# A change to a kernel

A Trainium2 kernel in raw Bass for eight cores. Each change is traced through the code before it is run; then its result is given, and at the end why.

## The inputs

From the reference program:

~~~python
D_MODEL = 1024
BATCH = 8
SEQ = 2048
DEPTH = 1
D_CONF = D_MODEL // 2
D_SC = D_MODEL // 2
GROUP = 128
CONF_KERNEL = 31
SC_KERNEL = 3
N_BRANCH = 2
D_FF = int(math.ceil(8 * D_MODEL / 3 / 256) * 256)
D_IN = 2 * D_CONF + 3 * D_SC + N_BRANCH * D_MODEL
RMS_EPS = 1e-6
LN_EPS = 1e-5
kernel_name = "hybrid_conformer_shortconv_gated_adaln_block"
def setup_inputs(seed: int = 0) -> dict:
    key = jax.random.key(seed)
    ks = jax.random.split(key, 24)
    L, D = DEPTH, D_MODEL
    n = lambda k, shape, s: (jax.random.normal(k, shape, jnp.float32) * s)
    return {
        "x": n(ks[0], (BATCH, SEQ, D), 1.0),
        "c": n(ks[1], (BATCH, D), 1.0),
        "w_ada": n(ks[2], (L, D, 6 * D), 0.3 * D ** -0.5),
        "b_ada": n(ks[3], (L, 6 * D), 0.02),
        "norm1_g": 1.0 + n(ks[4], (L, D), 0.02),
        "w_in": n(ks[5], (L, D, D_IN), D ** -0.5),
        "b_glu": n(ks[6], (L, 2 * D_CONF), 0.02),
        "conf_dw_w": n(ks[7], (L, CONF_KERNEL, D_CONF), CONF_KERNEL ** -0.5),
        "conf_dw_b": n(ks[8], (L, D_CONF), 0.02),
        "conf_ln_g": 1.0 + n(ks[9], (L, D_CONF), 0.02),
        "conf_ln_b": n(ks[10], (L, D_CONF), 0.02),
        "conf_w_out": n(ks[11], (L, D_CONF, D), D_CONF ** -0.5),
        "conf_b_out": n(ks[12], (L, D), 0.02),
        "sc_dw_w": n(ks[13], (L, SC_KERNEL, D_SC), SC_KERNEL ** -0.5),
        "sc_w_out": n(ks[14], (L, D_SC, D), D_SC ** -0.5),
        "b_gate": n(ks[15], (L, N_BRANCH * D), 0.02),
        "w_o": n(ks[16], (L, D, D), D ** -0.5),
        "norm2_g": 1.0 + n(ks[17], (L, D), 0.02),
        "w_gu": n(ks[18], (L, D, 2 * D_FF), D ** -0.5),
        "w_down": n(ks[19], (L, D_FF, D), D_FF ** -0.5),
        "final_g": 1.0 + n(ks[20], (D,), 0.02),
    }
~~~

## The kernel

This version passes the check below. Parts that the changes do not touch are left out, as marked.

~~~python
from contextlib import ExitStack
import numpy as np
import concourse.bass as bass
import concourse.mybir as mybir
from concourse.bass_utils import run_bass_kernel_spmd
F32 = mybir.dt.float32
BF16 = mybir.dt.bfloat16
ALU = mybir.AluOpType
AF = mybir.ActivationFunctionType
NCORES = 8
S = 2048
TU = 512
# ... lines 13 to 17 left out
NH = (512, 384)
NP = 11
TCUT = ((0, 6), (6, 9), (9, 10), (10, 11))
CHAIN = ((0, 1, 2, 3, 4, 5, 6, 7), (1, 0, 3, 2, 5, 4, 7, 6), (0, 1, 2, 3, 4, 5, 6, 7), (1, 0, 3, 2, 5, 4, 7, 6), (0, 1, 2, 3, 4, 5, 6, 7))
# ... lines 22 to 24 left out
O_XS, O_H, O_VEC, O_CST, O_MOD, O_GM, O_BP, M = 0, 65536, 98304, 99344, 100176, 100368, 100432, 100480
# ... lines 26 to 32 left out
O_CVP, O_GCS, O_ACC = M + 16384, M + 32896, M + 36992
O_MIX, O_GSB, O_GY = M + 16384, M + 57472, M + 105728
O_AB, O_SG, O_OT, O_OT3 = M + 16384, M + 81920, M + 102400, 0
O_N2, O_N2SQ, O_SUMB = M + 94208, M + 86016, M + 61440
O_HW = O_H + 10240
# ... lines 38 to 44 stand in the diff
NWR, NOT, NOTB = 4, 4, 6
class Book:
    def __init__(self):
        self.known, self.noted, self.count = {}, {}, {}
    def again(self):
# ... lines 50 to 54 left out
    def at(self, *key):
        return self.known[key] if self.known else ("mm", 0)
# ... lines 57 to 59 left out
    def wait_ge(self, sem, n):
        if self.had.get(sem, 0) < n:
            self.had[sem] = n
            self.e.wait_ge(self.sems[sem], n)
def _order():
# ... lines 65 to 67 left out
    def step():
        if pend:
            s.append(pend.pop(0))
    def flush():
        while pend:
# ... lines 73 to 75 left out
    def ln(r):
        pend.extend([("ln_a", r), ("ln_b", r)] + [("ln_s", j, r) for j in range(4)])
# ... lines 78 to 83 left out
    def sc(j, r, hook=()):
        s.append(("sc_g", j, r))
        s.extend(hook)
# ... lines 87 to 94 left out
    def bg_start():
        s.append(("bg_c",))
        for _ in range(NRING):
            bg_dma()
    def bg_step():
        if bg["dot"] < NBG:
# ... lines 101 to 103 left out
            if bg["dot"] == NBG:
                s.append(("bg_end",))
                s.extend([("xr", r) for r in range(2)])
# ... lines 107 to 165 left out
    def next_load():
        n = place["n"]
        if n < len(loads) - 4:
            s.append(("load",) + loads[n] + ("CDAB"[n % 4],))
        if n == len(loads) - 5:
            s.extend([("load",) + loads[n + 1 + i] + ("H%d" % i,) for i in range(4)])
        place["n"] += 1
    def gu(j, r):
        s.append(("gu", j, r))
    def wo(r, after):
# ... lines 176 to 181 left out
        for (i, (m, rr)) in enumerate(o):
            s.append(("wo", m, rr))
            if r > 0:
                s.extend([("pr2", q, r - 1) for q in ({0: (0,), 1: (1,), 2: (2, 3)} if r == 1 else {q: (q,) for q in range(4)}).get(i, ())])
            if rr == 3 and m in (3, 7):
                next_load()
# ... lines 188 to 190 left out
    def appliers(kind, r):
        left = [(kind, r, k) for k in range(KD)]
        def one():
            if left:
                s.append(left.pop(0))
        return left, one
    def pipeline(units, sq, st, ap):
# ... lines 198 to 200 left out
        s.extend([(st, 0), (sq, 1)])
        for r in range(2, NR):
            left, one = appliers(ap, r - 2)
            units(r, one)
            while left:
# ... lines 206 to 208 left out
            s.extend([(st, r - 1), (sq, r)])
    pipeline(wo, "sq2", "st2", "h2")
    def sums(h, q):
        return [("ss", h, q, i) for i in range(4)]
    def pairs(h, c):
        return [("tt", h, c, i) for i in range(4)]
    def group(h, q):
        s.append(("dga", h, q))
        if q < 3:
            s.extend(sums(h, q + 1))
        s.append(("dgb", h, q))
        s.extend([("sqf", 2 * h + 1, 2 * q + 1), ("sqf", 2 * h + 1, 2 * q), ("sqf", 2 * h, 2 * q), ("sqf", 2 * h, 2 * q + 1)])
    def ffn(h, rest):
        todo, gsum = [], []
        tsum = [("ht", h, x, i) for x in range(4) for i in range(2)]
        def tick(j, r):
            if j == 0 and h == 1:
                s.append(("stf", r - 2))
            elif rest:
                s.append(rest.pop(0))
                if h == 0 and j < 3 and s[-1][2] in (1, 2, 3, 4) and s[-1][1] == 2:
                    s.append(("pr2", s[-1][2] - 1, 3))
                if s[-1][0] == "h2" and s[-1][2] == 7:
# ... lines 232 to 273 stand in the diff
    for q in range(4):
        group(0, q)
        next_load()
        next_load()
# ... lines 278 to 281 left out
    for m in range(KD):
        s.extend([("dt", m), ("sqf", 4, m)])
        if m < 2:
            s.append(("stf", 3 - m))
        elif m == 2:
            s.extend([("sm", 0), ("sm", 1)])
        else:
            s.append(("sm", m - 1))
        for _ in range(3 if m else 0):
            if rest:
                s.append(rest.pop(0))
    s.append(("sm", KD - 1))
    s.append(("stf", 4))
    s.extend([("out", 4, k) for k in range(KD)])
    return s
ORDER = _order()
SLOT_OF = {(t[1], t[2]): t[3] for t in ORDER if t[0] == "load"}
SLOT_OF.update({("w8", 0): "A", ("w8", 1): "B", ("w8", 2): "E"})
LOAD_AFTER = {
    ("w8", 3): [("ua", 1, 3)], ("w8", 4): [("ua", 3, 3)], ("w8", 5): [("sc_b", 2, 3)],
    ("w8", 6): [("sc_b", 3, 3)], ("w8", 7): [("gb", 1, 3)], ("w8", 8): [("gb", 3, 3)], ("w8", 9): [("gb", 5, 3)],
# ... lines 303 to 310 stand in the diff
    if _s[0] == "H":
        LOAD_AFTER[_k, _i] = [("gv", 21, 3)]
    else:
        _all = [t[1:] for t in ORDER if t[0] == "load" and t[3] == _s]
        LOAD_AFTER[_k, _i] = [LAST_USE[_all[_all.index((_k, _i, _s)) - 1][:2]]]
SC_SLOT = "EAB"
SC_W8 = (2, 3, 4)
SEMS = (
# ... lines 319 to 323 left out
    "zeroed", "csilu", "setup", "square_a", "square_d", "rstd", "xhat", "dot", "modul", "h_act", "h_dve", "h_pool",
    "sigm", "u_out", "stap", "conv_act", "conv_bf", "ln_act", "ln_dve", "s_out", "gcopy", "sc_dve", "sc_act",
    "d_sp0", "d_sp2", "d_sp3", "d_bk", "h_sum", "g_sum", "g_copy", "g_part", "d_back0", "d_back1", "t_out", "s_sum", "first_a", "part",
    "gate_sig", "gate_dve", "mix_out", "bg_silu", "bg_dve", "x_out", "norm_dve", "silu_g", "ff_out", "o_tile",
)
def emit(book):
# ... lines 330 to 336 left out
    w_d = {"w8": din("w8", [22, 128, 4096]), "w4": din("w4", [2, 128, 4096]), "wd": din("wd", [8, 128, 2816])}
    w_d.update({"w8b": w_d["w8"], "wdb": w_d["wd"]})
# ... lines 339 to 342 left out
    with ExitStack() as st:
# ... lines 344 to 358 left out
        mod, gm, bp1 = f32ap(O_MOD, 48), f32ap(O_GM, 16), f32ap(O_BP, 8)
# ... lines 360 to 376 left out
        rstdn, tmpn = ring32(O_N2, 2), ring32(O_N2 + 4096, 2)
# ... lines 378 to 380 left out
        tsum = [[bfap(o, NP * NH[h]).rearrange("p (j t) -> p j t", t=NH[h]) for o in O_T[h]] for h in range(2)]
        wsum = [[[bfap(o, NP * 128) for o in b] for b in O_S4[h]] for h in range(2)]
        htile = [[bfap(o + x * 4096, 4 * TU) for x in range(4)] for o in O_GT]
        gtile = [[[bfap(o + b * 4096 + i * 1024, 512) for i in range(4)] for b in range(2)] for o in O_GS]
        gm1, gu2, gy2, gc22 = ring32(O_GX, 4)
# ... lines 386 to 389 left out
        sg, otile = ring32(O_SG, 2), ring32(O_OT, NOT)
# ... lines 391 to 393 left out
        def hk(k, r):
            return hbuf[:, ((r // 2) * KD + k) * 2 * TU + (r % 2) * TU:((r // 2) * KD + k) * 2 * TU + (r % 2 + 1) * TU]
        def xk(k, r):
            if r > 1:
                return xhalf[:, k, (r - 2) * TU:(r - 1) * TU]
            return xs[:, (r * KD + k) * TU:(r * KD + k + 1) * TU]
        def xf(k, f):
            c0, n = PIECES[f]
            return xk(k, f) if f < 2 else xhalf[:, k, c0 - 2 * TU:c0 - 2 * TU + n]
# ... lines 403 to 406 left out
        def ff(j, r):
# ... lines 408 to 411 left out
            return hbuf[:, (h * KD + kh * 4) * 2 * TU:(h * KD + kh * 4 + 4) * 2 * TU].rearrange("p (k t) -> p k t", t=2 * TU)[
                :, :, nh * TU:(nh + 1) * TU]
        def gkey(h, j):
            return ("w8", "w8b")[h], 11 + j // 2
# ... lines 416 to 421 stand in the diff
            return slot[SLOT_OF[("wd", "wdb")[h], m]][:, kh * NP * 128:(kh + 1) * NP * 128]
        at = book.at
        def sig_of(sem, *keys):
            book.note(sem, 1, keys)
            return sems[sem], 1
# ... lines 427 to 432 left out
        def _(e):
# ... lines 434 to 448 left out
            def group(out, pairs, *keys):
                n = len(pairs)
                for i, (lt, rh) in enumerate(pairs):
# ... lines 452 to 456 left out
            def w8(s, blk, r):
                return [(slot[s][:, kt * 512 + blk * 128: kt * 512 + (blk + 1) * 128], hk(kt, r)) for kt in range(KD)]
            def w8_half(s, blk, r):
                c = (blk // 2) * 2048 + (blk % 2) * 128
                return [(slot[s][:, c + kt * 256:c + kt * 256 + 128], hk(kt, r)) for kt in range(KD)]
# ... lines 462 to 467 left out
            def stream(k, r):
                w.wait_ge(*at("h1", r, k))
                w.wait_ge(*at("w8h", 0, k // 4))
                for blk in range(4):
# ... lines 472 to 474 left out
                    mm = e.matmul(out, lhsT=lt, rhs=hk(k, r), start=(k == 0), stop=(k == KD - 1))
# ... lines 476 to 528 left out
            def sc_part(kind, q, j, r):
                n = j * 3 + q
                w.wait_ge(*at("w8", SC_W8[n // 4]))
                wait_h(r)
                group(next_bank((kind, j, r)), w8(SC_SLOT[n // 4], n % 4, r), (kind, j, r))
            def gate(m, r):
                i = 5 + m // 2
                s, blk = SLOT_OF["w8", i], (m % 2) * 2
                w.wait_ge(*at("w8", i))
                wait_h(r)
                group(next_bank(("ga", m, r)), w8(s, blk, r), ("ga", m, r))
# ... lines 540 to 545 left out
                group(next_bank(("gb", m, r)), w8(s, blk + 1, r), ("gb", m, r))
# ... lines 547 to 552 left out
            def wo(m, r):
                out = next_bank(("wo", m, r))
                w.wait_ge(*at("w8", 9 + m // 4))
# ... lines 556 to 569 left out
            def gu(j, r):
                key = ("w8" if r < 2 else "w8b", 11 + j // 2)
                s, blk = SLOT_OF[key], (j % 2) * 2
                w.wait_ge(*at(*key))
                wait_h(r, "h2")
                group(gu_bank(("gg", j, r), 13), w8(s, blk, r), ("gg", j, r))
                clock["t"] += 8
                group(gu_bank(("gv", j, r), 15), w8(s, blk + 1, r), ("gv", j, r))
                clock["t"] += 8
            def quarter(h, j, i, out, lhs, rhs, start=True):
                for p in range(4):
                    mm = e.matmul(out, lhsT=lhs[:, p, :], rhs=rhs[:, p, :], start=(start and p == 0), stop=(p == 3),
                                  skip_group_check=not start)
                clock["t"] += 4
                mm.then_inc(*done(("gm", h, j, i)))
            def wait_sums(h, j, i, x):
                w.wait_ge(*at("gs", h, j, i))
# ... lines 587 to 593 stand in the diff
                quarter(h, j, 0, gu_bank(("gA", h, j), 60), gpart(h, j, 0, 0), hpart(h, 0, 0))
                out = gu_bank(("gB", h, j), 11)
# ... lines 596 to 602 stand in the diff
                out = gu_bank(("gC", h, j), 38)
# ... lines 604 to 610 stand in the diff
                w.wait_ge(*at("gm1", h, j))
                quarter(h, j, 5, bank[in_bank["gA", h, j]], gpart(h, j, 0, 1), hpart(h, 1, 0), False)
            def seven_d(h, j):
                for part in range(2):
                    w.wait_ge(*at("ht", h, 3, part))
                w.wait_ge(*at("gc22", h, j))
                quarter(h, j, 6, bank[in_bank["gC", h, j]], gpart(h, j, 1, 1), as4(htile[h][3], TU), False)
# ... lines 618 to 631 left out
            def pair_a(h, q):
                s1, s2, s3, s4 = wsum[h][q % 2]
                t1, t2, t3 = tsum[h]
# ... lines 635 to 637 left out
                for j in range(20):
                    for nh in range(2):
                        w.wait_ge(*at("ff", j, 2 * h + nh))
                w.wait_ge(*at("ff", 20, 2 * h))
                w.wait_ge(*at("ff", 20, 2 * h + 1))
# ... lines 643 to 645 left out
                product(h, q, 1, out, s2, t2, True, 2)
                product(h, q, 2, pair_bank(("dd", h, q)), s1, t1, True, 0)
                out = pair_bank(("dc", h, q))
                w.wait_ge(*at("ss", h, q, 3))
                product(h, q, 3, out, s3, t3, True, 1)
            def pair_b(h, q):
                s4 = wsum[h][q % 2][3]
                w.wait_ge(*at("u2", h, q))
                w.wait_ge(*at("ff", 21, 2 * h + 1))
                product(h, q, 4, bank[in_bank["db", h, q]], s4, fpair(h, 1, 1, 0, NP), True)
# ... lines 656 to 659 left out
            def down(m):
                out = next_bank(("dt", m))
                w.wait_ge(*at("wdb", m))
                group(out[:, 0:256], [(wpart(1, m, kh)[:, p * 128:(p + 1) * 128], ff(2 * p + kh, 3)[:, 256:512])
# ... lines 664 to 722 left out
        def _(e):
# ... lines 724 to 731 left out
            def rstd1(r):
# ... lines 733 to 736 left out
                e.activation(out=rs1[r % 2], in_=psum("st1", r), func=AF.Ln, bias=vcol(C_EPSR)).then_inc(
                    *sig_of("rstd", ("lnv1", r), ("freed", "st1", r)))
                w.wait_ge(*at("lnv1", r))
                e.activation(out=rs1[r % 2], in_=rs1[r % 2], func=AF.Exp, scale=-0.5).then_inc(*sig_of("rstd", ("rs1", r)))
            def h1_tile(k, r):
# ... lines 742 to 744 left out
                e.activation(out=hk(k, r), in_=xstk(k, r), func=AF.Identity, bias=mod[:, k:k + 1], scale=gm[:, k:k + 1]).then_inc(
                    *sig_of("h_act", ("h1", r, k)))
            def gains(k):
                w.wait_ge(*at("gb1"))
                w.wait_ge(*at("dot_sc", k))
                e.activation(out=gm[:, k:k + 1], in_=mod[:, 8 + k:9 + k], func=AF.Identity, bias=gb1[:, k:k + 1]).then_inc(
                    *sig_of("modul", ("gm1", k)))
                w.wait_ge(*at("dot_sh", k))
                e.activation(out=mod[:, k:k + 1], in_=mod[:, k:k + 1], func=AF.Identity, bias=vcol(C_BADA + k)).then_inc(
# ... lines 754 to 772 left out
            def glu(j, r):
# ... lines 774 to 779 left out
                e.activation(out=sig[i], in_=psum("ub", j, r), func=AF.Sigmoid, bias=vcol(C_BGLU + 4 + j)).then_inc(
                    *sig_of("sigm", ("sig", j, r), ("freed", "ub", j, r)))
            def conv(j, r):
# ... lines 783 to 788 left out
                e.activation(out=c32[:, j * TU:(j + 1) * TU], in_=psum("cv", j, r), func=AF.Identity, bias=vcol(C_DWB + j)).then_inc(
                    *sig_of("conv_act", ("c32", j, r)))
                e.activation(out=csq[:, j * TU:(j + 1) * TU], in_=psum("cv", j, r), func=AF.Square, bias=vcol(C_DWB + j)).then_inc(
                    *sig_of("conv_act", ("csq", j, r), ("freed", "cv", j, r)))
            def ln_a(r):
# ... lines 794 to 796 left out
                e.activation(out=mean_sb, in_=psum("mu", r), func=AF.Identity).then_inc(
                    *sig_of("ln_act", ("mean", r), ("freed", "mu", r)))
            def ln_b(r):
                w.wait_ge(*at("var", r))
                e.activation(out=sqv2, in_=sqv2, func=AF.Ln, bias=vcol(C_EPSL)).then_inc(*sig_of("ln_act", ("lnv", r)))
# ... lines 802 to 804 left out
                e.activation(out=rstd2, in_=sqv2, func=AF.Exp, scale=-0.5).then_inc(*sig_of("ln_act", ("rstd2", r)))
            def ln_s(j, r):
# ... lines 807 to 810 left out
                e.activation(out=tile(sbuf_s, j, r), in_=t1[j % 2], func=AF.Silu, bias=vcol(C_LNB + j), scale=vcol(C_LNG + j)).then_inc(
                    *sig_of("s_out", ("s", j, r)))
            def sc_g(j, r):
# ... lines 814 to 822 left out
                e.activation(out=gcs[i], in_=psum("sc_g", j, r), func=AF.Identity).then_inc(
                    *sig_of("gcopy", ("gcs", j, r), ("freed", "sc_g", j, r)))
            def sc_v(j, r):
# ... lines 826 to 830 left out
                e.activation(out=acc[i], in_=cvp[j % 2][:, r * TU + 2: r * TU + 2 + TU], func=AF.Identity,
                             scale=vcol(C_SCW + j * 3 + 2)).then_inc(*sig_of("sc_act", ("acc0", j, r)))
# ... lines 833 to 835 left out
            def gate(m, r):
# ... lines 837 to 842 left out
                e.activation(out=gsb[0], in_=psum("ga", m, r), func=AF.Sigmoid, bias=vcol(C_BGATE + m)).then_inc(
                    *sig_of("gate_sig", ("sga", m, r), ("freed", "ga", m, r)))
                w.wait_ge(*at("mm_gb", m, r))
                if n > 0:
                    w.wait_ge(*at("mix", (n - 1) // NR, (n - 1) % NR))
                e.activation(out=gsb[1], in_=psum("gb", m, r), func=AF.Sigmoid, bias=vcol(C_BGATE + 8 + m)).then_inc(
                    *sig_of("gate_sig", ("sgb", m, r), ("freed", "gb", m, r)))
            def squares(name, x_key, mm_old, r):
                for k in range(KD):
# ... lines 852 to 854 left out
                    e.activation(out=sq2[k], in_=xk(k, r), func=AF.Square).then_inc(*sig_of("square_a", (name, r, k)))
            def rstd_n(name, r, old):
                w.wait_ge(*at("mm_" + name, r))
                if old:
                    w.wait_ge(*at(*old))
                e.activation(out=rstdn[r % 2], in_=psum(name, r), func=AF.Ln, bias=vcol(C_EPSR)).then_inc(
                    *sig_of("rstd", ("lnv" + name, r), ("freed", name, r)))
# ... lines 862 to 873 stand in the diff
                w.wait_ge(*at("mm_gg", j, r))
                if i in old_ff:
                    w.wait_ge(*at("ff", *old_ff[i]))
                old_ff[i] = (j, r)
                if r == 2 and j == 0:
                    w.wait_ge(*at("xdn", 7, 0))
                e.activation(out=sg[i], in_=psum("gg", j, r), func=AF.Silu).then_inc(
# ... lines 881 to 888 stand in the diff
            def seven_silu(h, j):
                for nh, src in ((0, psum("gA", h, j)), (1, gy2)):
                    r = 2 * h + nh
                    i = n_gu["i"] % 2
                    n_gu["i"] += 1
                    w.wait_ge(*(at("c12", h, j) if nh else at("mm_gm", h, j, 5)))
                    if i in old_ff:
                        w.wait_ge(*at("ff", *old_ff[i]))
                    old_ff[i] = (j, r)
                    e.activation(out=sg[i], in_=src, func=AF.Silu).then_inc(
                        *sig_of("silu_g", ("sg", j, r), *([] if nh else [("freed", "gA", h, j)])))
            def pair_copy(h, q):
                w.wait_ge(*at("mm_dg", h, q, 0))
                w.wait_ge(*(at("u2", h, q - 1) if q else at("mod2")))
                e.activation(out=m1t[h], in_=psum("da", h, q)[:, 0:NH[h]], func=AF.Identity).then_inc(*sig_of("first_a", ("m1", h, q)))
            def square_f(f, k):
# ... lines 905 to 923 left out
                if f == 4:
                    w.wait_ge(*at("sqf", f, k))
                    e.activation(out=xf(k, f), in_=xf(k, f), func=AF.Identity, scale=vcol(C_GF + k)).then_inc(*sig_of("gained", ("xg", k)))
            def rstd_f(f):
                n = PIECES[f][1]
                to = rstdn[f % 2][:, 0:n]
# ... lines 930 to 932 left out
                else:
                    w.wait_ge(*at("xn", f + 2, 7))
                e.activation(out=to, in_=psum("stf", f)[:, 0:n], func=AF.Ln, bias=vcol(C_EPSR)).then_inc(
                    *sig_of("rstd", ("lnvstf", f), ("freed", "stf", f)))
                w.wait_ge(*at("lnvstf", f))
                e.activation(out=to, in_=to, func=AF.Exp, scale=-0.5).then_inc(*sig_of("rstd", ("rsstf", f)))
# ... lines 939 to 943 left out
            for t in ORDER:
# ... lines 945 to 995 left out
        def _(e):
# ... lines 997 to 999 left out
            def sq1_tile(k, r):
# ... lines 1001 to 1003 left out
                e.tensor_tensor(out=sq1[r // 2][k], in0=xstk(k, r), in1=xstk(k, r), op=ALU.mult).then_inc(*sig_of("square_d", ("sq1", r, k)))
            def dot_pair(k):
# ... lines 1006 to 1011 left out
                e.scalar_tensor_tensor(out=junk[1], in0=wada[i][:, 1024:2048], scalar=vcol(C_G1 + k), in1=cact, op0=ALU.mult, op1=ALU.mult,
                                       accum_out=mod[:, 8 + k:9 + k]).then_inc(*sig_of("dot", ("dot_sc", k)))
                w.wait_ge(*at("wada", k, 0))
                e.scalar_tensor_tensor(out=junk[0], in0=wada[i][:, 0:1024], scalar=1.0, in1=cact, op0=ALU.mult, op1=ALU.mult,
                                       accum_out=mod[:, k:k + 1]).then_inc(*sig_of("dot", ("dot_sh", k)))
            def xhat(k, r):
# ... lines 1018 to 1020 left out
                e.tensor_tensor(out=xstk(k, r), in0=xstk(k, r), in1=rs1[r % 2], op=ALU.mult).then_inc(*sig_of("xhat", ("xhat", r, k)))
            def h1_tile(k, r):
# ... lines 1023 to 1025 left out
                e.tensor_scalar(out=hk(k, r), in0=xstk(k, r), scalar1=gm[:, k:k + 1], scalar2=mod[:, k:k + 1],
                                op0=ALU.mult, op1=ALU.add).then_inc(*sig_of("h_dve", ("h1", r, k)))
            def build_stap():
# ... lines 1029 to 1033 left out
                e.tensor_tensor(out=o3, in0=i3, in1=w3, op=ALU.mult).then_inc(*sig_of("stap", ("stap",)))
            def opening():
                e.memset(mod, 0.0).then_inc(*sig_of("setup", ("mod0",)))
                w.wait_ge(*at("vecs"))
                e.tensor_scalar(out=bp1, in0=vecs[:, C_BADA + 8:C_BADA + 16], scalar1=1.0, scalar2=None, op0=ALU.add).then_inc(
                    *sig_of("setup", ("bp1",)))
                w.wait_ge(*at("bp1"))
                e.tensor_tensor(out=gb1, in0=bp1, in1=vecs[:, C_G1:C_G1 + 8], op=ALU.mult).then_inc(*sig_of("setup", ("gb1",)))
# ... lines 1042 to 1054 left out
            def glu(j, r):
# ... lines 1056 to 1059 left out
                e.scalar_tensor_tensor(out=upad[:, j * UW + 32 + r * TU: j * UW + 32 + (r + 1) * TU], in0=psum("ua", j, r),
                                       scalar=vcol(C_BGLU + j), in1=sig[i], op0=ALU.add, op1=ALU.mult).then_inc(
                    *sig_of("u_out", ("u", j, r), ("freed", "ua", j, r)))
            def conv(j, r):
# ... lines 1064 to 1071 left out
                e.tensor_tensor(out=cbf[:, i * TU:(i + 1) * TU], in0=c32[:, (j - 1) * TU:j * TU], in1=c32[:, j * TU:(j + 1) * TU],
                                op=ALU.add).then_inc(*sig_of("conv_bf", ("cbf", i, r)))
                w.wait_ge(*at("csq", j, r))
                lo = csq[:, (j - 1) * TU:j * TU]
                e.tensor_tensor(out=lo, in0=lo, in1=csq[:, j * TU:(j + 1) * TU], op=ALU.add).then_inc(*sig_of("conv_bf", ("csq2", i, r)))
            def pair_sq2(i, r):
                w.wait_ge(*at("sq2", r, 2 * i + 1))
                e.tensor_tensor(out=sq2[2 * i], in0=sq2[2 * i], in1=sq2[2 * i + 1], op=ALU.add).then_inc(*sig_of("square_d", ("pr2", i, r)))
            def ln_a(r):
# ... lines 1081 to 1083 left out
                e.scalar_tensor_tensor(out=sqv2, in0=mean_sb, scalar=-1.0, in1=mean_sb, op0=ALU.mult, op1=ALU.mult).then_inc(
# ... lines 1085 to 1087 left out
                e.tensor_tensor(out=sqv2, in0=psum("m2", r), in1=sqv2, op=ALU.add).then_inc(
                    *sig_of("ln_dve", ("var", r), ("freed", "m2", r)))
            def ln_s(j, r):
# ... lines 1091 to 1099 left out
                e.tensor_tensor(out=t1[i], in0=t1[i], in1=rstd2, op=ALU.mult).then_inc(*sig_of("ln_dve", ("t1b", j, r)))
            def sc_v(j, r):
# ... lines 1102 to 1112 left out
                e.tensor_tensor(out=cv[:, 2 + r * TU: 2 + (r + 1) * TU], in0=psum("sc_v", j, r), in1=gcs[i], op=ALU.mult).then_inc(
                    *sig_of("sc_dve", ("cv_in", j, r), ("freed", "sc_v", j, r)))
            def sc_b(j, r):
# ... lines 1116 to 1118 left out
                e.scalar_tensor_tensor(out=acc[i], in0=cv[:, r * TU + 1: r * TU + 1 + TU], scalar=vcol(C_SCW + j * 3 + 1), in1=acc[i],
                                       op0=ALU.mult, op1=ALU.add).then_inc(*sig_of("sc_dve", ("acc1", j, r)))
                w.wait_ge(*at("acc1", j, r))
                e.scalar_tensor_tensor(out=acc[i], in0=cv[:, r * TU: r * TU + TU], scalar=vcol(C_SCW + j * 3), in1=acc[i],
                                       op0=ALU.mult, op1=ALU.add).then_inc(*sig_of("sc_dve", ("acc2", j, r)))
                w.wait_ge(*at("acc2", j, r))
                w.wait_ge(*at("mm_sc_b", j, r))
                e.tensor_tensor(out=tile(vbuf, j, r), in0=psum("sc_b", j, r), in1=acc[i], op=ALU.mult).then_inc(
                    *sig_of("sc_dve", ("v", j, r), ("freed", "sc_b", j, r)))
            def bg_dot(c):
# ... lines 1129 to 1133 left out
                e.scalar_tensor_tensor(out=junkG, in0=ringG[i], scalar=1.0, in1=cactG, op0=ALU.mult, op1=ALU.mult,
                                       accum_out=mod[:, 16 + c:17 + c]).then_inc(*sig_of("bg_dve", ("bg_dot", c)))
            def bg_end():
                w.wait_ge(*at("bg_dot", NBG - 1))
                e.tensor_tensor(out=mod[:, 16:48], in0=mod[:, 16:48], in1=vecs[:, C_BADA + 16:C_BADA + 48], op=ALU.add).then_inc(
                    *sig_of("bg_dve", ("mod2",)))
                w.wait_ge(*at("mod2"))
                e.scalar_tensor_tensor(out=gm[:, 8:16], in0=mod[:, 32:40], scalar=1.0, in1=vecs[:, C_G2:C_G2 + 8],
                                       op0=ALU.add, op1=ALU.mult).then_inc(*sig_of("bg_dve", ("gm2",)))
            def gate(m, r):
# ... lines 1144 to 1149 left out
                e.scalar_tensor_tensor(out=gy[i], in0=psum("gco", m, r), scalar=vcol(C_CBO + m), in1=gsb[0], op0=ALU.add, op1=ALU.mult).then_inc(
# ... lines 1151 to 1153 left out
                e.tensor_tensor(out=gsb[1], in0=psum("gsc", m, r), in1=gsb[1], op=ALU.mult).then_inc(
# ... lines 1155 to 1158 left out
                e.tensor_tensor(out=tile(mixed, m, r), in0=gsb[1], in1=gy[i], op=ALU.add).then_inc(*sig_of("mix_out", ("mix", m, r)))
            def wo(m, r):
                w.wait_ge(*at("mm_wo", m, r))
                w.wait_ge(*at("xr", r))
                w.wait_ge(*at("mod2"))
                e.scalar_tensor_tensor(out=xk(m, r), in0=psum("wo", m, r), scalar=mod[:, 16 + m:17 + m], in1=xk(m, r),
                                       op0=ALU.mult, op1=ALU.add).then_inc(*sig_of("x_out", ("xwo", m, r), ("freed", "wo", m, r)))
# ... lines 1166 to 1186 stand in the diff
                w.wait_ge(*at("mm_gv", j, r))
                w.wait_ge(*at("sg", j, r))
                w.wait_ge(*(at("mm_dg", 0, 3, 6) if r > 1 else at("mm_wo", 7, 3)))
                e.tensor_tensor(out=ff(j, r), in0=psum("gv", j, r), in1=sg[i], op=ALU.mult).then_inc(
                    *sig_of("ff_out", ("ff", j, r), ("freed", "gv", j, r)))
            def h_sum(h, x, i):
                b11, b12, b21, b22 = [hpart(h, kh, nh)[:, 2 * i:2 * i + 2, :] for kh in range(2) for nh in range(2)]
                t1, t2, t3, t4 = [as4(t, TU)[:, 2 * i:2 * i + 2, :] for t in htile[h]]
                for r in (2 * h, 2 * h + 1):
                    for k in range(KD):
                        w.wait_ge(*at("h2", r, k))
# ... lines 1198 to 1204 left out
                    w.wait_ge(*at("ht", h, 0, i))
                    e.tensor_tensor(out=t2, in0=b22, in1=t1, op=ALU.subtract).then_inc(*sig_of("h_sum", ("ht", h, 1, i)))
                elif x == 2:
                    e.tensor_tensor(out=t3, in0=b22, in1=b12, op=ALU.subtract).then_inc(*sig_of("h_sum", ("ht", h, 2, i)))
                else:
# ... lines 1210 to 1220 stand in the diff
                    e.tensor_tensor(out=s1, in0=a21, in1=a22, op=ALU.add).then_inc(*sig_of("g_sum", ("gs", h, j, 0)))
                elif i == 1:
                    w.wait_ge(*at("gs", h, j, 0))
                    e.tensor_tensor(out=s2, in0=s1, in1=a11, op=ALU.subtract).then_inc(*sig_of("g_sum", ("gs", h, j, 1)))
                elif i == 2:
                    w.wait_ge(*at("gs", h, j, 1))
                    e.tensor_tensor(out=s4, in0=a12, in1=s2, op=ALU.subtract).then_inc(*sig_of("g_sum", ("gs", h, j, 2)))
                else:
                    e.tensor_tensor(out=s3, in0=a11, in1=a21, op=ALU.subtract).then_inc(*sig_of("g_sum", ("gs", h, j, 3)))
# ... lines 1230 to 1244 stand in the diff
                w.wait_ge(*at("mm_gm", h, j, 3))
                e.tensor_tensor(out=gc22, in0=psum("gC", h, j), in1=gy2, op=ALU.add).then_inc(*sig_of("g_part", ("gc22", h, j)))
            def seven_c(h, j):
                w.wait_ge(*at("gc22", h, j))
                w.wait_ge(*at("mm_gm", h, j, 4))
                e.tensor_tensor(out=gy2, in0=psum("gE", h, j), in1=gy2, op=ALU.add).then_inc(
                    *sig_of("g_part", ("c12", h, j), ("freed", "gE", h, j)))
            def seven_d(h, j):
                w.wait_ge(*at("mm_gm", h, j, 6))
                e.tensor_tensor(out=gu2, in0=psum("gC", h, j), in1=gu2, op=ALU.add).then_inc(
                    *sig_of("g_part", ("c21", h, j), ("freed", "gC", h, j)))
                for nh, val in ((1, gc22), (0, gu2)):
# ... lines 1257 to 1259 left out
                    w.wait_ge(*at("sg", j, r))
                    w.wait_ge(*(at("mm_dg", 0, 3, 6) if h else at("mm_wo", 7, 3)))
                    e.tensor_tensor(out=ff(j, r), in0=val, in1=sg[i], op=ALU.mult).then_inc(*sig_of("ff_out", ("ff", j, r)))
                n_gu["i"] += 2
            def pair_sum(h, c, i):
                p0, p1 = TCUT[c]
                b11, b12, b21, b22 = [fpair(h, kh, nh, p0, p1) for kh in range(2) for nh in range(2)]
                t1, t2, t3 = [t[:, p0:p1, :] for t in tsum[h]]
                for j in range(2 * p0, 2 * p1):
                    for r in (2 * h, 2 * h + 1):
                        if i or j % 2 == 0:
                            w.wait_ge(*at("ff", j, r))
# ... lines 1272 to 1286 left out
            def weight_sum(h, q, i):
                s1, s2, s3, s4 = wsum[h][q % 2]
# ... lines 1289 to 1292 left out
                    w.wait_ge(*at("mm_dg", h, q - 2, 6))
                elif q == 1 and h == 0:
                    w.wait_ge(*at("mm_gv", 21, 1))
                elif q == 1:
# ... lines 1297 to 1308 stand in the diff
                elif i == 1:
                    w.wait_ge(*at("ss", h, q, 0))
                    e.tensor_tensor(out=s2, in0=s1, in1=a11, op=ALU.subtract).then_inc(*sig_of("s_sum", ("ss", h, q, 1)))
                elif i == 2:
                    w.wait_ge(*at("ss", h, q, 1))
                    e.tensor_tensor(out=s4, in0=a12, in1=s2, op=ALU.subtract).then_inc(*sig_of("s_sum", ("ss", h, q, 2)))
                else:
                    e.tensor_tensor(out=s3, in0=a11, in1=a21, op=ALU.subtract).then_inc(*sig_of("s_sum", ("ss", h, q, 3)))
            def gained_add(src, m, f, *keys):
                x = xf(m, f)
                e.scalar_tensor_tensor(out=x, in0=src, scalar=mod[:, 40 + m:41 + m], in1=x, op0=ALU.mult, op1=ALU.add).then_inc(*sig_of("part", *keys))
            def pair_a(h, q):
# ... lines 1321 to 1323 left out
                if h == 0:
                    for r in (0, 1):
                        w.wait_ge(*at("xn", r, m + 1))
                else:
                    w.wait_ge(*at("back", 0))
                    w.wait_ge(*at("back", 1))
# ... lines 1330 to 1334 left out
                else:
                    w.wait_ge(*at("ff", 21, 2 * h + 1))
                e.tensor_tensor(out=u2, in0=psum("db", h, q)[:, 0:n], in1=m1t[h], op=ALU.add).then_inc(*sig_of("part", ("u2", h, q)))
                w.wait_ge(*at("u2", h, q))
                w.wait_ge(*at("mm_dg", h, q, 2))
                e.tensor_tensor(out=y, in0=psum("dd", h, q)[:, 0:n], in1=u2, op=ALU.add).then_inc(
# ... lines 1341 to 1347 left out
            def pair_b(h, q):
                n = NH[h]
                m, f = 2 * q, 2 * h
                if h == 0:
                    w.wait_ge(*at("back0"))
# ... lines 1353 to 1363 left out
            def add(f, k):
                n = PIECES[f][1]
                at_k = CHAIN[f].index(k)
                i = n_sq["i"] % 2
                n_sq["i"] += 1
                before = CHAIN[f][at_k - 1]
                w.wait_ge(*at("sqf", f, k))
                w.wait_ge(*(at("added", f, before) if at_k > 1 else at("sqf", f, before)))
                if at_k < KD - 1:
                    e.tensor_tensor(out=total[f % 2][:, 0:n], in0=total[f % 2][:, 0:n], in1=sqx[i][:, 0:n], op=ALU.add).then_inc(
                        *sig_of("added", ("added", f, k)))
                else:
                    w.wait_ge(*(at("mm_stf", f - 2) if f > 1 else at("mm_wo", 7, 3)))
                    e.tensor_tensor(out=totalb[f % 2][:, 0:n], in0=total[f % 2][:, 0:n], in1=sqx[i][:, 0:n], op=ALU.add).then_inc(
                        *sig_of("added", ("added", f, k), ("total", f)))
            def final(f, k):
                n = PIECES[f][1]
                w.wait_ge(*at("rsstf", f))
                if f == 4:
                    w.wait_ge(*at("xg", k))
                    e.tensor_tensor(out=otile3[:, k * 256:(k + 1) * 256], in0=xf(k, 4), in1=rstdn[0][:, 0:256], op=ALU.mult).then_inc(
# ... lines 1385 to 1394 left out
                e.scalar_tensor_tensor(out=dst[:, 0:n], in0=xf(k, f), scalar=vcol(C_GF + k), in1=rstdn[f % 2][:, 0:n],
                                       op0=ALU.mult, op1=ALU.mult).then_inc(*sig_of("o_tile", ("ot", f, k)))
# ... lines 1397 to 1461 left out
        def _(e):
# ... lines 1463 to 1497 left out
            def h1_tile(k, r):
                w.wait_ge(*at("xhat", r, k))
                e.tensor_scalar(out=hk(k, r), in0=xstk(k, r), scalar1=gm[:, k:k + 1], scalar2=mod[:, k:k + 1],
                                op0=ALU.mult, op1=ALU.add).then_inc(*sig_of("h_pool", ("h1", r, k)))
            def final(k):
                w.wait_ge(*at("rsstf", 4))
                w.wait_ge(*at("xg", k))
                e.tensor_tensor(out=otile3[:, k * 256:(k + 1) * 256], in0=xf(k, 4), in1=rstdn[0][:, 0:256], op=ALU.mult).then_inc(
# ... lines 1506 to 1533 left out
        def _(e):
# ... lines 1535 to 1547 left out
            def opening():
# ... lines 1549 to 1558 left out
                w.wait_ge(*at("w8", 2))
# ... lines 1560 to 1596 left out
            def spill(r):
                w.wait_ge(*at("xn", r, 7))
                if r == 0:
                    e.dma_start(out=xsp0_d, in_=xs[:, 0:KD * TU]).then_inc(*landed("d_sp0", ("spill", 0)))
                    return
                dst = xsp_d.rearrange("p (k t) -> p k t", k=KD)[:, :, (r - 2) * TU:(r - 1) * TU]
# ... lines 1603 to 1613 stand in the diff
                n = 4 * 2 * TU
                e.dma_start(out=xs[:, KD * 2 * TU + i * n:KD * 2 * TU + (i + 1) * n], in_=xsp_d[:, i * n:(i + 1) * n]).then_inc(
                    *landed("d_back%d" % i, ("back", i)))
            def store(f, k):
# ... lines 1618 to 1628 left out
            for t in ORDER:
# ... lines 1630 to 1642 left out
                elif kind == "back0":
                    back_first()
                elif kind == "back":
                    back(*a)
# ... lines 1647 to 1670 left out
def _prep(x, c, w_ada, b_ada, norm1_g, w_in, b_glu, conf_dw_w, conf_dw_b, conf_ln_g, conf_ln_b, conf_w_out,
# ... lines 1672 to 1700 left out
    sb = lambda j: 1024 + 128 * j
# ... lines 1702 to 1719 left out
    w8 = np.stack(units, axis=0)
# ... lines 1721 to 1739 left out
~~~

## The check

Each version is built for the chip and then run in the instruction-level simulator with its race detector on. The run must end, and the outputs must be finite and agree with the reference within bounds. A version can fail by a data race, a semaphore race, a deadlock, NaN or inf, wrong values, a read of memory that it has not written, or a refusal by the build. The simulator fills memory that was never written with NaN and refuses most reads of bytes that still belong to an earlier tile.

## Change 1, to the kernel above

~~~diff
--- before.py
+++ after.py
@@ -38,7 +38,9 @@
 O_T = ((32768, 44032, 55296), (0, 8448, 16896))
 O_S4 = (((O_OT, O_OT + 2816, O_OT + 5632, O_N2 + 4096), (O_H + 1024, O_H + 3840, O_H + 6656, O_H + 9472)),
         ((O_H, O_H + 2816, O_H + 5632, O_N2 + 4096), (O_OT, O_OT + 2816, O_OT + 5632, 25344)))
-SQ = ((3, 4, 5, 6, 7, 8, 9), (2, 3, 4, 5, 6, 7, 8, 9))
+GROUPS = (((0,), (1,), (2,), (3,), (4, 5, 6), (7, 8), (9, 10, 11), (12, 13), (14, 15, 16), (17, 18), (19,), (20,), (21,)),
+          ((0,), (1,), (2, 3, 4), (5, 6, 7), (8, 9, 10), (11, 12, 13), (14, 15, 16), (17, 18, 19), (20,), (21,)))
+SEQ = tuple([j for g in gs for j in g[:-1]] for gs in GROUPS)
 O_GT, O_GS, O_GX = (0, 32768), (O_OT, O_H), O_N2SQ
 O_M1, O_U2, O_Y = (O_H + 12288, O_H + 8448), O_SG, O_SG + 2048
 NBG, NRING = 32, 6
@@ -232,42 +234,60 @@
                     s.append(("spill", s[-1][1]))
             if tsum:
                 s.append(tsum.pop(0))
-            if gsum:
-                s.append(gsum.pop(0))
+            for _ in range(2):
+                if gsum:
+                    s.append(gsum.pop(0))
             for _ in range(1 if j < 20 else 2):
                 if todo:
                     s.append(todo.pop(0))
-        for q in range(11):
-            j = 2 * q
-            if j in (12, 18, 20):
-                todo.extend(pairs(h, {12: 0, 18: 1, 20: 2}[j]))
-            if h == 1 and q == 5:
+        r0, r1 = 2 * h, 2 * h + 1
+        finished, cuts, unit = set(), [12, 18, 20], {"q": 0}
+        def finish(j):
+            finished.add(j)
+            if cuts and all(x in finished for x in range(cuts[0])):
+                todo.extend(pairs(h, {12: 0, 18: 1, 20: 2}[cuts.pop(0)]))
+            if j == 18:
+                todo.extend(sums(h, 0))
+            if j == SEQ[h][-1]:
+                s.append(("back", 0) if h == 1 else ("back0",))
+            while {2 * unit["q"], 2 * unit["q"] + 1} <= finished:
+                unit["q"] += 1
+                next_load()
+        for n, g in enumerate(GROUPS[h]):
+            if h == 1 and g[0] == 11:
                 s.append(("back", 1))
-            if q == SQ[h][-1] + 1:
-                s.append(("back", 0) if h == 1 else ("back0",))
-            if q + 1 in SQ[h]:
-                gsum.extend([("gs", h, j + 2, i) for i in range(4)])
-            r0, r1 = 2 * h, 2 * h + 1
-            if q in SQ[h]:
+            js, jp = g[:-1], g[-1]
+            for i, j in enumerate(js):
+                at_j = SEQ[h].index(j)
+                if at_j + 1 < len(SEQ[h]):
+                    gsum.extend([("gs", h, SEQ[h][at_j + 1], x) for x in range(4)])
                 s.append(("sa", h, j))
-                tick(j, r0)
-                gu(j + 1, r0)
-                tick(j, r1)
-                s.append(("sb", h, j))
-                tick(j + 1, r0)
-                gu(j + 1, r1)
-                tick(j + 1, r1)
+                if len(js) == 1:
+                    tick(j, r0)
+                    gu(jp, r0)
+                    tick(j, r1)
+                    s.append(("sb", h, j))
+                    tick(jp, r0)
+                    gu(jp, r1)
+                    tick(jp, r1)
+                else:
+                    s.append(("sb", h, j))
+                    tick(j, r0)
+                    gu(jp, (r0, r1)[i])
+                    tick(j, r1)
                 s.extend([("sc", h, j), ("sd", h, j)])
-            else:
-                for jj in (j, j + 1):
-                    if jj == 19:
-                        todo.extend(sums(h, 0))
-                    for r in (r0, r1):
-                        gu(jj, r)
-                        tick(jj, r)
-            if j == 18 and q in SQ[h]:
-                todo.extend(sums(h, 0))
-            next_load()
+                if len(js) == 2:
+                    tick(jp, (r0, r1)[i])
+                finish(j)
+            if not js:
+                if n + 1 < len(GROUPS[h]) and SEQ[h] and GROUPS[h][n + 1][0] == SEQ[h][0]:
+                    gsum.extend([("gs", h, SEQ[h][0], x) for x in range(4)])
+                for r in (r0, r1):
+                    gu(jp, r)
+                    tick(jp, r)
+            finish(jp)
+        s.extend(gsum)
+        gsum.clear()
         assert not rest and not gsum and not tsum
         s.extend(todo + pairs(h, 3))
     ffn(0, [("h2", 2, k) for k in range(KD)] + [("st2", 3)] + [("h2", 3, k) for k in range(KD)])
@@ -303,8 +323,12 @@
     ("w8", 10): [("gb", 7, 3)], ("w8", 11): [("ga", 7, 3), ("gsc", 7, 3)], ("w8", 12): [("ga", 7, 3), ("gsc", 7, 3)],
     ("w8", 13): [("wo", 3, 3)], ("w8", 14): [("wo", 7, 3)],
 }
-_uses = [(("w8" + sfx, 11 + q), ("gv", 2 * q + 1, r)) for q in range(11) for sfx, r in (("", 1), ("b", 3))]
-_uses = [(w, ("gm", r // 2, 2 * (w[1] - 11), 6) if w[1] - 11 in SQ[r // 2] else (n, j, r)) for w, (n, j, r) in _uses]
+_uses = []
+for _t in ORDER:
+    if _t[0] == "gu":
+        _uses.append(((("w8", "w8b")[_t[2] // 2], 11 + _t[1] // 2), ("gv",) + _t[1:]))
+    elif _t[0] == "sd":
+        _uses.append(((("w8", "w8b")[_t[1]], 11 + _t[2] // 2), ("gm",) + _t[1:] + (6,)))
 LAST_USE = dict(_uses + [(("wd", m), ("dg", 0, m // 2, 6)) for m in range(KD)])
 _fl = [t[1:] for t in ORDER if t[0] == "load" and (t[1], t[2]) not in LOAD_AFTER and t[1] in ("w8", "wd", "w8b", "wdb")]
 for _k, _i, _s in _fl:
@@ -416,6 +440,8 @@
         def gpart(h, j, mh, kh):
             b = (j % 2) * 2 + mh
             return slot[SLOT_OF[gkey(h, j)]].rearrange("p (k c) -> p k c", c=512)[:, kh * 4:kh * 4 + 4, b * 128:(b + 1) * 128]
+        def before(h, j, n=1):
+            return SEQ[h][SEQ[h].index(j) - n]
         def as4(tile4, n):
             return tile4.rearrange("p (k c) -> p k c", c=n)
         def wpart(h, m, kh):
@@ -587,7 +613,7 @@
                 for part in range(2):
                     w.wait_ge(*at("ht", h, x, part))
             def seven_a(h, j):
-                s1, s2, s3, s4 = [as4(t, 128) for t in gtile[h][(j // 2) % 2]]
+                s1, s2, s3, s4 = [as4(t, 128) for t in gtile[h][SEQ[h].index(j) % 2]]
                 w.wait_ge(*at(*gkey(h, j)))
                 wait_h(2 * h, "h2")
                 wait_h(2 * h + 1, "h2")
@@ -596,7 +622,7 @@
                 wait_sums(h, j, 1, 1)
                 quarter(h, j, 1, out, s2, as4(htile[h][1], TU))
             def seven_b(h, j):
-                s1, s2, s3, s4 = [as4(t, 128) for t in gtile[h][(j // 2) % 2]]
+                s1, s2, s3, s4 = [as4(t, 128) for t in gtile[h][SEQ[h].index(j) % 2]]
                 out = gu_bank(("gD", h, j), 14)
                 wait_sums(h, j, 0, 0)
                 quarter(h, j, 2, out, s1, as4(htile[h][0], TU))
@@ -604,7 +630,7 @@
                 wait_sums(h, j, 3, 2)
                 quarter(h, j, 3, out, s3, as4(htile[h][2], TU))
             def seven_c(h, j):
-                s4 = as4(gtile[h][(j // 2) % 2][3], 128)
+                s4 = as4(gtile[h][SEQ[h].index(j) % 2][3], 128)
                 out = gu_bank(("gE", h, j), 14)
                 w.wait_ge(*at("gs", h, j, 2))
                 quarter(h, j, 4, out, s4, hpart(h, 1, 1))
@@ -862,12 +888,11 @@
                 w.wait_ge(*at("lnv" + name, r))
                 e.activation(out=rstdn[r % 2], in_=rstdn[r % 2], func=AF.Exp, scale=-0.5).then_inc(*sig_of("rstd", ("rs" + name, r)))
             def h2(r, k):
-                if k % 2 == 0:
-                    w.wait_ge(*at("tmp", r, k))
-                    w.wait_ge(*at("gm2"))
-                    w.wait_ge(*at("mm_gb", 7, r))
-                    e.activation(out=hk(k, r), in_=tmpn[0], func=AF.Identity, bias=mod[:, 24 + k:25 + k], scale=gm[:, 8 + k:9 + k]).then_inc(
-                        *sig_of("h_act", ("h2", r, k)))
+                w.wait_ge(*at("tmp", r, k))
+                w.wait_ge(*at("gm2"))
+                w.wait_ge(*at("mm_gb", 7, r))
+                e.activation(out=hk(k, r), in_=tmpn[k % 2], func=AF.Identity, bias=mod[:, 24 + k:25 + k], scale=gm[:, 8 + k:9 + k]).then_inc(
+                    *sig_of("h_act", ("h2", r, k)))
             def gu(j, r):
                 i = n_gu["i"] % 2
                 n_gu["i"] += 1
@@ -881,8 +906,8 @@
                     *sig_of("silu_g", ("sg", j, r), ("freed", "gg", j, r)))
             def seven_copy(h, j):
                 w.wait_ge(*at("mm_gm", h, j, 0))
-                if j // 2 > SQ[h][0]:
-                    w.wait_ge(*at("gu2", h, j - 2))
+                if j != SEQ[h][0]:
+                    w.wait_ge(*at("gu2", h, before(h, j)))
                 elif h == 0:
                     w.wait_ge(*at("mm_st2", 3))
                 e.activation(out=gm1, in_=psum("gA", h, j), func=AF.Identity).then_inc(*sig_of("g_copy", ("gm1", h, j)))
@@ -1166,21 +1191,10 @@
             def h2(r, k):
                 w.wait_ge(*at("rsst2", r))
                 w.wait_ge(*at("xwo", k, r))
-                if k % 2 == 1:
-                    w.wait_ge(*at("gm2"))
-                    if k > 1 or r > 0:
-                        w.wait_ge(*at("h2", r if k > 1 else r - 1, k - 2 if k > 1 else 7))
-                    e.scalar_tensor_tensor(out=tmpn[1], in0=xk(k, r), scalar=gm[:, 8 + k:9 + k], in1=rstdn[r % 2],
-                                           op0=ALU.mult, op1=ALU.mult).then_inc(*sig_of("norm_dve", ("tmp", r, k), ("xn", r, k)))
-                    w.wait_ge(*at("tmp", r, k))
-                    w.wait_ge(*at("mm_gb", 7, r))
-                    e.tensor_scalar(out=hk(k, r), in0=tmpn[1], scalar1=mod[:, 24 + k:25 + k], scalar2=None, op0=ALU.add).then_inc(
-                        *sig_of("h_dve", ("h2", r, k)))
-                else:
-                    if k > 1 or r > 0:
-                        w.wait_ge(*at("h2", r if k > 1 else r - 1, k - 2 if k > 1 else 6))
-                    e.tensor_tensor(out=tmpn[0], in0=xk(k, r), in1=rstdn[r % 2], op=ALU.mult).then_inc(
-                        *sig_of("norm_dve", ("tmp", r, k), ("xn", r, k)))
+                if k > 1 or r > 0:
+                    w.wait_ge(*at("h2", r if k > 1 else r - 1, k - 2 if k > 1 else 6 + k))
+                e.tensor_tensor(out=tmpn[k % 2], in0=xk(k, r), in1=rstdn[r % 2], op=ALU.mult).then_inc(
+                    *sig_of("norm_dve", ("tmp", r, k), ("xn", r, k)))
             def gu(j, r):
                 i = n_gu["i"] % 2
                 n_gu["i"] += 1
@@ -1210,11 +1224,11 @@
                     w.wait_ge(*at("ht", h, 1, i))
                     e.tensor_tensor(out=t4, in0=b21, in1=t2, op=ALU.subtract).then_inc(*sig_of("h_sum", ("ht", h, 3, i)))
             def g_sum(h, j, i):
-                s1, s2, s3, s4 = [as4(t, 128) for t in gtile[h][(j // 2) % 2]]
+                s1, s2, s3, s4 = [as4(t, 128) for t in gtile[h][SEQ[h].index(j) % 2]]
                 a11, a12, a21, a22 = [gpart(h, j, mh, kh) for mh in range(2) for kh in range(2)]
                 w.wait_ge(*at(*gkey(h, j)))
-                if j // 2 - 2 >= SQ[h][0]:
-                    w.wait_ge(*at("mm_gm", h, j - 4, 4))
+                if SEQ[h].index(j) > 1:
+                    w.wait_ge(*at("mm_gm", h, before(h, j, 2), 4))
                 elif h == 1:
                     w.wait_ge(*at("mm_dg", 0, 3, 6))
                 if i == 0:
@@ -1230,15 +1244,15 @@
             def seven_a(h, j):
                 w.wait_ge(*at("gm1", h, j))
                 w.wait_ge(*at("mm_gm", h, j, 1))
-                if j // 2 > SQ[h][0]:
-                    w.wait_ge(*at("ff", j - 2, 2 * h))
+                if j != SEQ[h][0]:
+                    w.wait_ge(*at("ff", before(h, j), 2 * h))
                 e.tensor_tensor(out=gu2, in0=psum("gB", h, j), in1=gm1, op=ALU.add).then_inc(
                     *sig_of("g_part", ("gu2", h, j), ("freed", "gB", h, j)))
             def seven_b(h, j):
                 w.wait_ge(*at("gu2", h, j))
                 w.wait_ge(*at("mm_gm", h, j, 2))
-                if j // 2 > SQ[h][0]:
-                    w.wait_ge(*at("sg", j - 2, 2 * h + 1))
+                if j != SEQ[h][0]:
+                    w.wait_ge(*at("sg", before(h, j), 2 * h + 1))
                 e.tensor_tensor(out=gy2, in0=psum("gD", h, j), in1=gu2, op=ALU.add).then_inc(
                     *sig_of("g_part", ("gy1", h, j), ("freed", "gD", h, j)))
                 w.wait_ge(*at("gy1", h, j))
@@ -1297,12 +1311,12 @@
                     for k in range(4, KD):
                         w.wait_ge(*at("stored", 1, k))
                 elif h == 0:
-                    w.wait_ge(*at("mm_gm", 0, 2 * SQ[0][-1], 6))
+                    w.wait_ge(*at("mm_gm", 0, SEQ[0][-1], 6))
                     w.wait_ge(*at("mod2"))
                     w.wait_ge(*at("h2", 3, 6))
                     w.wait_ge(*at("h2", 3, 7))
                 else:
-                    w.wait_ge(*at("mm_gm", 1, 2 * SQ[1][-1], 6))
+                    w.wait_ge(*at("mm_gm", 1, SEQ[1][-1], 6))
                     w.wait_ge(*at("mm_dg", 0, 3, 6))
                 if i == 0:
                     e.tensor_tensor(out=s1, in0=a21, in1=a22, op=ALU.add).then_inc(*sig_of("s_sum", ("ss", h, q, 0)))
@@ -1603,11 +1617,11 @@
                 e.dma_start(out=dst, in_=xhalf[:, :, (r - 2) * TU:(r - 1) * TU]).then_inc(*landed("d_sp%d" % r, ("spill", r)))
             def back_first():
                 w.wait_ge(*at("spill", 0))
-                w.wait_ge(*at("mm_gm", 0, 2 * SQ[0][-1], 6))
+                w.wait_ge(*at("mm_gm", 0, SEQ[0][-1], 6))
                 e.dma_start(out=xs[:, 0:KD * TU], in_=xsp0_d).then_inc(*landed("d_bk", ("back0",)))
             def back(i):
                 if i == 0:
-                    w.wait_ge(*at("mm_gm", 1, 2 * SQ[1][-1], 6))
+                    w.wait_ge(*at("mm_gm", 1, SEQ[1][-1], 6))
                 w.wait_ge(*at("spill", 2))
                 w.wait_ge(*at("spill", 3))
                 w.wait_ge(*at("mm_dg", 0, 3, 6))
~~~

### Trace

1. Hunks in order.
 - Constants: SQ goes; GROUPS and SEQ come in. SEQ[0] = 4,5,7,9,10,12,14,15,17; SEQ[1] = 2,3,5,6,8,9,11,12,14,15,17,18.
 - `_order.ffn`: two gsum pops per tick; a new group loop with `finish`, issuing sa/sb/sc/sd, gu, ht, gs, back, loads and weight sums.
 - LAST_USE: derived from ORDER, for the w8/w8b slots.
 - `before` and gtile parity: by SEQ index instead of j//2 (PE and DVE).
 - h2: ACT now writes hk for every k from tmpn[k%2]; DVE writes only tmpn.
 - Waits in seven_copy, g_sum, seven_a, seven_b: `before(h, j)` instead of j-2, j-4.
 - weight_sum, back_first, back: SEQ[h][-1] instead of 2*SQ[h][-1].

2. `finish` and cuts. For h=0, finish(11) satisfies range(12), finish(17) range(18), finish(19) range(20). Each pops one cut, so pairs 0, 1 and 2 are queued once each. `unit["q"]` advances when 2q and 2q+1 are both finished; the order of j is ascending, so next_load runs 11 times per half, as before. SEQ[0][-1]=17 queues back0 after its sd, and SEQ[1][-1]=18 queues back 0 after its sd. This closes.

3. Slot reuse. Unit 3 (j=6,7), h=0: gu(6,0), gu(6,1), then sd(7). The last entry in ORDER wins the dict, giving ("gm",0,7,6). Unit 2 (j=4,5) ends at ("gm",0,5,6). Do DVE reads of the slot by g_sum outlive that? Quarters 1 to 4 wait on gs 0..3 through `wait_sums` and `w.wait_ge(*at("gs", h, j, 2))`, and the Trainium skill's TensorE page states that matmuls start and complete in program order. So gm 6 follows all four sums. Closed.

4. gtile reuse. SEQ[k+1] uses parity (k+1)%2, as SEQ[k-1] did. `w.wait_ge(*at("mm_gm", h, before(h, j, 2), 4))` waits for quarter 4, which reads s4, the last gtile operand used. The PE side takes the same index. Closed by that line.

5. tmpn. For k<2 and r>0 DVE waits h2(r-1, 6+k), so tmpn[0] waits on k=6 and tmpn[1] on k=7; otherwise on k-2. ACT waits `tmp` before reading, and also gm2. The new operands (an fp32 SBUF input, [P,1] bias and scale) are what the even tiles already had. Closed.

6. sg ring. Each two-seven group now has one gu between sb and sd, so n_gu is odd at the first sd. On ACT, seven 4 takes i=1 for nh=0 and i=0 for nh=1. The DVE line that picks i in seven_d is among the left-out lines 1257 to 1259; `n_gu["i"] += 2` after the loop is printed, but the index itself is not. This point is not settled and nothing is rested on it.

7. First seven of h=0, j=4. Ticks before sa(0,4): j=0,1,2,3 give 8 ticks. tsum has 8 entries, so all eight ht tokens precede it. gs for j=4 is queued in group (3,) and drained by its two ticks at two each. `rest` has popped h2(2,0..7) only, so ("st2",3) lands in the first tick after sb(0,4), while seven_copy waits `at("mm_st2", 3)`. Does that lock? PE runs sa and sb on h2, weights, gs and ht, all with earlier tokens, and reaches st2. Its pr2 tokens were placed at ticks 2 to 5, with j<3. The ACT copy then proceeds and DVE's seven_a follows. The printed lines show no cycle, the bank chooser being left out.

8. First seven of h=1, j=2. Groups (0,) and (1,) each give two ticks, so 4 ticks precede sa(1,2). Each tick runs `if tsum: s.append(tsum.pop(0))` once; only the gsum pop was doubled. tsum is `("ht", h, x, i) for x in range(4) for i in range(2)`. Popped by then: ht(0,0), ht(0,1), ht(1,0), ht(1,1). Sums x=2 and x=3 remain.

9. ORDER from there, group (2,3,4), i=0: sa(1,2), sb(1,2), tick, gu(4,2), tick, sc(1,2), sd(1,2), then a tick of jp. The first tick after sb adds ht(2,0), the second ht(2,1). ht(3,0) and ht(3,1) come only at the jp tick after sd(1,2) and at a tick of j=3.

10. Does PE need them sooner? seven_a uses `wait_sums(h, j, 1, 1)`, satisfied by the tokens before it. seven_b runs quarter 2 with htile 0, then `wait_sums(h, j, 3, 2)`, whose loop is `w.wait_ge(*at("ht", h, x, part))` for x=2, both parts. So quarter 3 needs ht(1,2,0) and ht(1,2,1).

11. Who makes these, and can it run ahead? h_sum stands in the Vector section (`*sig_of("h_sum", ("ht", h, 2, i))`). The DVE queue is strict FIFO by the Trainium skill's page on TensorE. Its sb work is seven_b, which after gy1 executes `w.wait_ge(*at("mm_gm", h, j, 3))` to form gc22. With seven_b taken at its token, DVE blocks there until PE ends quarter 3; PE waits for ht(1,2,·), which lies behind that wait on the same queue. That is a cycle.

12. The dispatch loop of DVE is left out; could it run seven_b later, say at sc? Then ht(1,2,0) would come in time, but ht(1,2,1) stands behind DVE's gu(4,2), which waits `mm_gv` of gu(4,2), and PE issues that only after quarter 3. Also, PE seven_d waits `at("ht", h, 3, part)` before quarter 6, and only 4+2=6 ht tokens precede sd(1,2), so x=3 is missing. DVE seven_d waits `at("mm_gm", h, j, 6)`, and ht(3,·) come after it. That is a cycle at sd too. Escaping both needs DVE to take its tokens out of ORDER, which nothing printed suggests.

13. Did the passing code avoid this? There SQ[1] began at q=2, j=4: four plain units gave 8 ticks, so all eight sums preceded. Starting at j=2 halves that, and neither the `assert not rest and not gsum and not tsum` at the end of ffn nor the final `s.extend(gsum)` moves an ht token forward.

14. Remaining places. For h=1, back 1 at g[0]==11 writes bytes 49152 to 65536, clear of htile[1] at 32768 to 49152; back 0 covers htile[1] and waits gm(1,18,6). weight_sum for q=0 waits SEQ[h][-1]. These close.

15. Weighing: the h=0 half shows no certain fault in the printed lines, with the sg index in the left-out lines as a lesser doubt. At the first seven-product unit of h=1, PE waits for half-sums that DVE would issue only after a wait on that same PE product. This holds on every schedule, so the forecast is a deadlock in the second half of the feed-forward.

Verdict before the run: it deadlocks (chance of passing: 4 in 100).

### Result

The version deadlocked.

~~~text
DeadlockException: Deadlock detected!
simulate(): machine quiescent with 5 timeline(s) still parked — deadlock:
  Core 0: PE waits for DVE, DVE waits for PE.
  Core 0: PE is stuck at I-3972 (EventSemaphore, just before kernel.py:607): s_h_sum (Sem187) is 12 and must be >= 13. DVE I-8013 (TensorTensor, kernel.py:1222) would add 1, but comes 3 instructions after I-8010, where DVE is stuck; 3 more instructions would add to it.
  Core 0: DVE is stuck at I-8010 (EventSemaphore, just before kernel.py:1260): s_mm (Sem100) is 430 and must be >= 431. PE I-3977 (Matmult, kernel.py:607) would add 1, but comes 5 instructions after I-3972, where PE is stuck; 151 more instructions would add to it.
  Core 0: PL is stuck at I-8735 (EventSemaphore, just before kernel.py:1495): s_mm (Sem100) is 430 and must be >= 445. PE I-3977 (Matmult, kernel.py:607) would add 1, but comes 5 instructions after I-3972, where PE is stuck; 151 more instructions would add to it.
  Core 0: SP is stuck at I-8979 (EventSemaphore, just before kernel.py:1637): s_o_tile (Sem206) is 2 and must be >= 3. DVE I-8012 (TensorScalarPtr, kernel.py:1409) would add 1, but comes 2 instructions after I-8010, where DVE is stuck; 34 more instructions would add to it.
  Core 0: ACT is stuck at I-6157 (EventSemaphore, just before kernel.py:905): s_mm (Sem100) is 430 and must be >= 432. PE I-3977 (Matmult, kernel.py:607) would add 1, but comes 5 instructions after I-3972, where PE is stuck; 151 more instructions would add to it.
~~~

## Trying a fix

Steps 8 to 11 found this. s_h_sum 12 is eight half-sums of h=0 plus the four popped before sa(1,2); 13 is ht(1,2,0). PE stops at kernel.py:607 for it, and DVE at 1260 for s_mm 431, gm(1,2,3). All eight sums need tokens before the first seven-product unit.

~~~diff
--- before.py
+++ after.py
@@ -233,6 +233,7 @@
                 if s[-1][0] == "h2" and s[-1][2] == 7:
                     s.append(("spill", s[-1][1]))
-            if tsum:
-                s.append(tsum.pop(0))
+            for _ in range(1 + h):
+                if tsum:
+                    s.append(tsum.pop(0))
             for _ in range(2):
                 if gsum:
~~~

Four ticks at two pops place all eight half-sums of h=1 before sa(1,2), so steps 10 and 12 both lose their cycle; h=0 keeps its eight ticks at one pop. The order of the sums is unchanged, and their printed waits, on h2 and on earlier sums, are met by earlier tokens. The risk is in the rest of h=1, which has not run: the sg index in the left-out lines and the reuse of slots under two-seven groups. The same grouping ran through h=0 without a stall, which weighs for passing. Chance of passing: 80 in 100.

The patched version passed the check.

The pass confirms that the cycle is gone; the patched version was not run on a chip. The patch cures the fault and keeps `GROUPS`, giving up only the wider spacing of half 1's sums. "All eight sums need tokens before the first seven-product unit" is too strong: six are needed before `("sb", 1, 2)`, and x=3 only before `("sd", 1, 2)`. By the printed lines, two extra pops in `ffn` before `("sb", 1, 2)` would also do, since the two ticks between it and `("sd", 1, 2)` then place x=3; this was not run. The try's "same grouping" is also too strong: half 0 has two-seven groups of the same form, but its own list in `GROUPS`.

## Why change 1 failed

A wait cannot be met when the instruction that would meet it stands, in its own engine's queue, behind a wait for something that comes after the first wait. Here PE waits before quarter 3 for ht(1,2,0), and DVE has that sum behind its wait for quarter 3. The rule follows from the code's waits, with the Trainium skill's statement on its TensorE page that the Vector queue is strict FIFO. Before the change, the four plain units ahead of `SQ[1]`'s first entry protected these lines. The change left two plain units and also, in a two-seven group, took away the two ticks between `sa` and `sb`; with those ticks kept, six tokens would precede `("sb", 1, 2)` and eight `("sd", 1, 2)`. A chip would hang as well.

The trace in hindsight. The forecast was right, and steps 8 to 11 decided it. Step 11 rested on an unprinted dispatch loop ("With seven_b taken at its token"); the message confirms that DVE runs it there, so step 12's alternative was not needed. Step 7's open question about half 0 is settled: the run got through half 0 to the first seven-product unit of half 1. Step 6's sg index stayed open on left-out lines; the deadlock does not test it, but the patched version's pass speaks against a fault there. No second fault showed.

To carry over. When units that consume incrementally emitted sums are moved earlier in a shared order, or lose emission slots between their own steps, count the emission slots before each wait of the first consumer in each half. Compare that count with every sum the wait needs. The two engines lock when a needed sum is queued behind a wait for work that the consumer does only after its own wait.
